# A change to a kernel

A Trainium2 kernel in raw Bass. Each change is traced through the code before it is run; then its result is given, and at the end why.

## The inputs

From the reference program:

~~~python
D_MODEL = 1024
BATCH = 1
SEQ = 1024
DEPTH = 1
N_HEADS = 8
HEAD_DIM = 64
N_KV_HEADS = 2
GROUP = N_HEADS // N_KV_HEADS
ATTN_WIDTH = N_HEADS * HEAD_DIM
KV_WIDTH = 2 * N_KV_HEADS * HEAD_DIM
N_NSA_BRANCHES = 3
CMP_BLOCK = 32
CMP_STRIDE = 16
CMP_HIDDEN = 64
SEL_BLOCK = 64
SEL_TOP_N = 16
WINDOW = 512
Q_BLOCK = 128
POOL_GROUPS = 4
POOL_GROUP_DIM = 128
POOL_WIDTH = POOL_GROUPS * POOL_GROUP_DIM
POOL_WINDOWS = (2, 4, 8, 16)
N_MIXERS = 2
D_FF = 4 * D_MODEL
IN_WIDTH = ATTN_WIDTH + N_NSA_BRANCHES * KV_WIDTH + N_NSA_BRANCHES * N_HEADS + POOL_WIDTH + N_MIXERS * D_MODEL
EPS = 1e-6
NEG = -1e30
FORCE = 1e6
kernel_name = "nsa_pool_gated_hybrid"
_drawn_inputs = setup_inputs
def setup_inputs(seed: int = 0) -> dict:
    key = jax.random.key(seed)
    ks = jax.random.split(key, 16)
    def nrm(k, shape, fan_in):
        return jax.random.normal(k, shape, jnp.float32) * (fan_in ** -0.5)
    def gain(k, shape):
        return 1.0 + 0.02 * jax.random.normal(k, shape, jnp.float32)
    return {
        "x": jax.random.normal(ks[0], (BATCH, SEQ, D_MODEL), jnp.float32),
        "norm1_g": gain(ks[1], (DEPTH, D_MODEL)),
        "w_in": nrm(ks[2], (DEPTH, D_MODEL, IN_WIDTH), D_MODEL),
        "cmp_pe": 0.02 * jax.random.normal(ks[3], (DEPTH, 2, CMP_BLOCK, HEAD_DIM), jnp.float32),
        "cmp_w1": nrm(ks[4], (DEPTH, 2, CMP_BLOCK, HEAD_DIM, CMP_HIDDEN), CMP_BLOCK * HEAD_DIM),
        "cmp_w2": nrm(ks[5], (DEPTH, 2, CMP_HIDDEN, HEAD_DIM), CMP_HIDDEN),
        "w_attn_proj": nrm(ks[6], (DEPTH, ATTN_WIDTH, D_MODEL), ATTN_WIDTH),
        "w_pool": nrm(ks[7], (DEPTH, POOL_GROUPS, POOL_GROUP_DIM, POOL_GROUP_DIM), POOL_GROUP_DIM),
        "pool_scale": gain(ks[8], (DEPTH, POOL_WIDTH)),
        "w_pool_proj": nrm(ks[9], (DEPTH, POOL_WIDTH, D_MODEL), POOL_WIDTH),
        "w_out": nrm(ks[10], (DEPTH, D_MODEL, D_MODEL), D_MODEL),
        "norm2_g": gain(ks[11], (DEPTH, D_MODEL)),
        "w_ff1": nrm(ks[12], (DEPTH, D_MODEL, D_FF), D_MODEL),
        "w_ff2": nrm(ks[13], (DEPTH, D_FF, D_MODEL), D_FF),
        "final_g": gain(ks[14], (D_MODEL,)),
    }
def setup_inputs(seed=0):
    import zlib
    import numpy as np
    out = dict(_drawn_inputs(seed))
    spreads = {}
    factors = {'norm1_g': 4.742,
     'cmp_pe': 200.0,
     'pool_scale': 18.338,
     'norm2_g': 13.312,
     'final_g': 23.653}
    for name, (base, spread) in spreads.items():
        noise = np.random.default_rng([zlib.crc32(name.encode()), seed]).standard_normal(out[name].shape)
        drawn = base * np.exp(spread * noise) if base else spread * noise
        out[name] = __import__('jax').numpy.asarray(drawn.astype(out[name].dtype))
    for name, factor in factors.items():
        out[name] = (out[name] * factor).astype(out[name].dtype)
    return out
~~~

## The kernel

This version passes the check below. Parts that the changes do not touch are left out, as marked.

~~~python
import concourse.bass as bass
from concourse import mybir
from contextlib import ExitStack
def hybrid_trunk(nc, x, norm1_g, w_in, cmp_pe, cmp_w1, cmp_w2, w_attn_proj, w_pool, pool_scale,
                 w_pool_proj, w_out, norm2_g, w_ff1, w_ff2, final_g, out):
    f32 = mybir.dt.float32
    f32r = mybir.dt.float32r
    ALU = mybir.AluOpType
    ACT = mybir.ActivationFunctionType
    P = 128
    S, D = x.shape[1], x.shape[2]
    KT = D // P
    TT = S // P
    HALF = 512
    FF = w_ff1.shape[2]
    HEADS, HD, GROUPS = 8, 64, 2
    GR = HEADS // GROUPS
# ... lines 18 to 21 left out
    EPS = 1e-6
# ... lines 23 to 29 left out
    NZ = N1
# ... lines 31 to 36 left out
    FIN_STEP = KT + 1
    M_KHID, M_VHID, M_CMP, M_POOL, M_VS, M_GATE, M_VW, N_MISC = 3, 5, 6, 14, 15, 17, 18, 19
    GELU_C = 0.7978845608028654
    w_in_u = w_in[0].rearrange("(k p) n -> p k n", p=P)
# ... lines 41 to 46 left out
    with ctx:
        def sem(name):
            return ctx.enter_context(nc.semaphore(name))
# ... lines 50 to 57 left out
        def place(name, shape, dt=f32):
            off = cursor[0]
            cursor[0] += size_of(shape)
            assert cursor[0] <= END, (name, cursor[0] - END)
            return nc.alloc_sbuf_tensor_at(name, shape, dt, offset=off)
        wraw = place("wraw", [P, 2, KT, P])
        whi = place("whi", [P, 2, KT, P], f32r)
        wlo = place("wlo", [P, 2, KT, P], f32r)
        ahi = place("ahi", [P, KT, S], f32r)
        alo = place("alo", [P, KT, S], f32r)
        ident = place("ident", [P, P])
        ones = place("ones", [P, P])
        gcol = place("gcol", [P, KT + 4])
        g2, psc = gcol[:, 0:KT], gcol[:, KT:]
# ... lines 72 to 77 stand in the diff
        mx = place("mx", [P, 2, GR, 3])
        nb = place("nb", [P, 2, GR, 3])
# ... lines 80 to 86 stand in the diff
        vS = place("vS", [P, TT, GROUPS, 2 * HD], f32r)
        vW = place("vW", [P, TT, GROUPS, 2 * HD], f32r)
# ... lines 89 to 119 left out
        xt = place("xt", [P, TT, D])
# ... lines 121 to 125 left out
        assert after_x == QUERIES and cursor[0] <= STAGE
        cursor[0] = STAGE
# ... lines 128 to 133 stand in the diff
        tB = place("tB", [P, PAD + S])
        icnt = place("icnt", [P, 4, PAD])
        wp = place("wp", [P, 4, P])
        gate_t = place("gate_t", [P, TT * NG])
        assert cursor[0] <= after_x
# ... lines 139 to 149 left out
        cursor[0] = ARENA
# ... lines 151 to 176 left out
        cursor[0] = ARENA
        gfb = place("gfb", [P, D])
        sqo = place("sqo", [P, D])
        ost = place("ost", [P, 2, D])
        psU = ctx.enter_context(nc.psum_tensor("psU", [P, 4, HALF], f32))
        psX = ctx.enter_context(nc.psum_tensor("psX", [P, 4, HALF], f32))
        psS0 = psU[:, 0:2, :].rearrange("p b n -> p (b n)")
        psS1 = psU[:, 2:4, :].rearrange("p b n -> p (b n)")
        proj = nc.dram_tensor("proj_scratch", [N1 * P, S], f32).ap()
        oscr = nc.dram_tensor("attn_scratch", [HEADS * HD, S], f32).ap()
        zscr = nc.dram_tensor("gate_scratch", [2 * D, S], f32).ap()
        x_in = [sem(f"x_in{t}") for t in range(TT)]
        const_in, gain_t, gain_ready = sem("const_in"), sem("gain_t"), sem("gain_ready")
        w_raw = [sem("w_raw0"), sem("w_raw1")]
        w_hi, w_lo = sem("w_hi"), sem("w_lo")
        u_done = sem("u_done")
# ... lines 193 to 200 stand in the diff
        gate_in, vs_in, vw_in, ks_in, kw_in = sem("gate_in"), sem("vs_in"), sem("vw_in"), sem("ks_in"), sem("kw_in")
        icnt_ready, pad_ready = sem("icnt_ready"), sem("pad_ready")
# ... lines 203 to 220 left out
        res = [sem("res0"), sem("res1")]
        relu = [sem("relu0"), sem("relu1")]
# ... lines 223 to 232 stand in the diff
        def proj_col(n):
            return O_POOL + P * n if n < U_GATE else O_GATE if n == U_GATE else O_GATE - 6 * P + P * (n - U_KC) if n < U_Q \
                else P * (n - U_Q)
# ... lines 236 to 257 left out
        def fin_bank(t):
            return (psU if t >= 6 else psX)[:, 2 * (t % 2):2 * (t % 2) + 2].rearrange("p b n -> p (b n)")
        def turn_bank(t, q):
            return (psX[:, q], psX[:, 2 + q], psU[:, 2 + q])[t % 3]
        block = ctx.enter_context(nc.Block())
        @block.sync
        def _(sp):
            def load(n, src, slot):
# ... lines 266 to 283 stand in the diff
            sp.dma_start(pet[:], cmp_pe[0].rearrange("b (j l) d -> j b (l d)", l=2)).then_inc(cw_in, 16)
            def load_unit(n):
                if n < N1:
                    load(n, w_in_u[:, :, bass.ds(proj_col(n), P)], n % 2)
                elif n < N3:
                    q = n - NZ
                    load(n, w_in_u[:, :, bass.ds(O_MERGE + (q % 2) * D + (q // 2) * P, P)], n % 2)
                else:
                    load_ab(n, n % 2, n - N3)
            def load_parts(n, slot, low, high):
                sp.wait_ge(w_hi, n - 1)
                sp.wait_ge(w_lo, n - 1)
                sp.dma_start(wraw[:, slot, 0:4], low).then_inc(w_raw[slot], 16)
                sp.dma_start(wraw[:, slot, 4:8], high).then_inc(w_raw[slot], 16)
            def load_ab(n, slot, m):
                load_parts(n, slot, w_ap_u[:, :, bass.ds(P * m, P)], w_pp_u[:, :, bass.ds(P * m, P)])
# ... lines 300 to 386 left out
            def load_x(t, peeled, slot):
                if not peeled:
                    sp.wait_ge(xr_t, t - 1)
                sp.dma_start(xr[:, slot], x[0, bass.ds(P * t, P), :]).then_inc(xr_in[slot], 16)
# ... lines 391 to 430 left out
            def store_out(t):
                sp.wait_ge(fin_o, t + 1)
                sp.dma_start(out[0, t * P:(t + 1) * P, :], ost[:, t % 2]).then_inc(st_out[t % 2], 16)
            for i in range(HALVES):
                m = i % KT
                load(NL + i, w_ff2_u[:, KT * (ROUNDS - 1):KT * ROUNDS, m * P:(m + 1) * P], (NL + i) % 2)
                if i == 3:
                    sp.wait_ge(u_done, 2 * NL)
                    sp.dma_start(gfb[:], final_g.partition_broadcast(P)).then_inc(gf_in, 16)
# ... lines 440 to 446 left out
        def _(pool):
# ... lines 448 to 450 left out
                ins.then_inc(chain_p, 1)
                pool.wait_ge(chain_p, count[0])
# ... lines 453 to 470 stand in the diff
                      allow_small_or_imprecise_dtypes=True)
            link(pool.iota(TC[:], pattern=[[-P, TT], [CSTRIDE, CP]], base=CBLOCK - 1, channel_multiplier=-1,
# ... lines 473 to 494 left out
            pool.memset(chid[:, :, :, NCMP:CP], 0.0).then_inc(consts, 1)
            for n in range(NZ + 2, N3):
                pool.wait_ge(w_hi, n + 1)
                pool.wait_ge(p_ready, GR * (n - NZ - 1) + 1)
                pool.wait_ge(w_lo, n)
                nc.gpsimd.tensor_tensor(wlo[:, n % 2], wraw[:, n % 2], whi[:, n % 2].bitcast(f32), ALU.subtract).then_inc(w_lo, 1)
            for m in range(KT):
                for h in range(2):
# ... lines 503 to 505 left out
                    if m == 0:
                        pool.tensor_tensor(sqa[:, h * HALF:(h + 1) * HALF], xs, xs, ALU.mult).then_inc(sq_sum, 1)
                    else:
                        link(pool.tensor_tensor(sqt[:], xs, xs, ALU.mult))
                        pool.wait_ge(sq_sum, s)
                        pool.tensor_tensor(sqa[:, h * HALF:(h + 1) * HALF], sqa[:, h * HALF:(h + 1) * HALF], sqt[:],
                                           ALU.add).then_inc(sq_sum, 1)
# ... lines 513 to 551 stand in the diff
                nc.scalar.activation(cz[:, 0:GROUPS * NCMP], cv[:, 0:GROUPS * NCMP], ACT.Tanh, scale=GELU_C).then_inc(gelu_tanh, 1)
            def value_hi(s, vt, q):
                act.wait_ge(misc, s)
                ps = psX[:, (s - 1) % 4].rearrange("p (t g d) -> p t g d", t=4, g=GROUPS)
                nc.scalar.activation(vt[:, 4 * q:4 * q + 4, :, 0:HD], ps, ACT.Copy).then_inc(v_hi, 1)
            def key_hi(dst, src, s):
                act.wait_ge(s, 32)
                nc.scalar.activation(dst[:], src[:], ACT.Copy).then_inc(k_hi, 1)
            def query_hi(it):
                act.wait_ge(q_in[it % 2], 32 * (it // 2 + 1))
                if it >= 2:
# ... lines 563 to 569 stand in the diff
                evac_proj(n, n % 2, slice(n, n + 1), 16 * (n // 2) if n >= 2 else None)
                if n == 8:
# ... lines 572 to 578 left out
                if n == 12:
                    act.wait_ge(misc, M_GATE)
                    nc.scalar.activation(gate_t[:], psX[:, (M_GATE - 1) % 4, 0:TT * NG], ACT.Tanh, scale=0.5).then_inc(gate_tanh, 1)
# ... lines 582 to 585 left out
            def exponentials(it, r, k):
# ... lines 587 to 590 left out
                nc.scalar.activation(PB[it % 2][:, r, lo:hi], PB[it % 2][:, r, lo:hi], ACT.Exp,
                                     scale=2.0 ** -(g * GR + r + 1), bias=nb[:, it % 2, r, k:k + 1],
                                     accum_out=esum[:, it % 2, r, k:k + 1]).then_inc(exp_done, 1)
            def prob_hi(B, kind):
# ... lines 595 to 598 left out
                nc.scalar.activation(pth[0:rows, B % 2], psX[0:rows, B % 2], ACT.Copy).then_inc(pt_hi, 1)
            def out_half(it):
# ... lines 601 to 603 left out
                nc.scalar.activation(otmp[:], psX[HD:P, 2], ACT.Copy).then_inc(o_half, 1)
            def gate_hi(q, h):
                act.wait_ge(u_done, 2 * (NZ + q) + h + 1)
                if q:
                    act.wait_ge(st_z[h], 16 * q)
                nc.scalar.activation(zst[:, h], psX[:, 3], ACT.Tanh, scale=0.5).then_inc(z_ready, 1)
# ... lines 610 to 635 left out
            def part_hi(dst, src):
                nc.scalar.activation(dst, src, ACT.Copy).then_inc(yo_hi, 1)
# ... lines 638 to 647 left out
            def mixed(m, u):
                act.wait_ge(xr_t, m + 1)
                nc.scalar.activation(xT[:, 0:4, bass.ds(P * m, P)],
                                     psX[:, 2 * u].rearrange("p (k t) -> p k t", k=4), ACT.Copy).then_inc(xT_a, 1)
                for h in range(2):
                    act.wait_ge(c_sum, 2 * m + h + 1)
                    nc.scalar.activation(ahi[:, bass.ds(m, 1), h * HALF:(h + 1) * HALF], ct[:, h:h + 1], ACT.Copy,
                                         scale=0.5).then_inc(c_hi, 1)
# ... lines 656 to 660 left out
            def out_evac(m):
                for h in range(2):
                    act.wait_ge(res[h], m + 1)
                    nc.scalar.activation(h2hi[:, bass.ds(m, 1), h * HALF:(h + 1) * HALF], xT[:, bass.ds(m, 1), h * HALF:(h + 1) * HALF],
                                         ACT.Copy, scale=g2[:, bass.ds(m, 1)]).then_inc(h2_hi, 1)
# ... lines 666 to 670 left out
            def up_evac(n, u, s, t):
                for h in range(2):
                    act.wait_ge(u_done, 2 * n + h + 1)
                    nc.scalar.activation(rel[:, h], psU[:, 2 * u + h], ACT.Relu).then_inc(relu[h], 1)
                for h in range(2):
                    act.wait_ge(rsq_ready, s + h + 1)
                    nc.scalar.activation(ahi[:, bass.ds(t, 1), h * HALF:(h + 1) * HALF], rsq[:, h:h + 1], ACT.Copy).then_inc(hid_hi, 1)
            def up_round(r):
                with act.Fori(0, KT // 2) as j:
                    for u in range(2):
                        n = N5 + u
                        split_hi(n + 1 + 2 * j + 2 * KT * r, (n + 1) % 2, 16 * j + 16 * KT * r + raw_need(n + 1))
                        up_evac(n + 2 * j + 2 * KT * r, u, 2 * KT * r + 4 * j + 2 * u, 2 * j + u)
            with act.Fori(0, ROUNDS - 1) as r:
                up_round(r)
                n = N5 + KT
                with act.Fori(0, KT // 2) as j:
                    for u in range(2):
                        split_hi(n + u + 1 + 2 * j + 2 * KT * r, (n + u + 1) % 2,
                                 16 * j + 16 * KT * r + raw_need(n + u + 1))
            up_round(ROUNDS - 1)
            def square_f(t):
                act.wait_ge(fin_t, t + 1)
                if t:
# ... lines 695 to 702 stand in the diff
                    act.wait_ge(w_raw[n % 2], raw_need(n))
                    act.wait_ge(u_done, 2 * NL + i)
                    nc.scalar.activation(whi[:, n % 2], wraw[:, n % 2], ACT.Copy).then_inc(w_hi, 1)
                if FIN_STEP <= i < FIN_STEP + TT // 2:
                    square_f(i - FIN_STEP)
                    root_f(i - FIN_STEP)
# ... lines 709 to 714 left out
        def _(dve):
# ... lines 716 to 718 left out
                ins.then_inc(chain_v, 1)
                dve.wait_ge(chain_v, count[0])
# ... lines 721 to 740 stand in the diff
                    last = nc.vector.tensor_tensor(alo[:, 4 * q:4 * q + 4, t * P:(t + 1) * P],
# ... lines 742 to 762 stand in the diff
            step = [0]
            def wait_misc():
# ... lines 765 to 767 left out
            def pool_mix(k):
                cur, bufs = up[:, k], [tA, tB]
                for d in range(k + 1):
                    nxt = bufs[d % 2]
                    link(nc.vector.tensor_tensor(nxt[:, PAD:], cur[:, PAD:], cur[:, PAD - 2 ** d:PAD + S - 2 ** d], ALU.add))
                    cur = nxt
                dst = bufs[(k + 1) % 2]
                nc.vector.tensor_tensor(dst[:, PAD:2 * PAD], cur[:, PAD:2 * PAD], icnt[:, k], ALU.mult)
                link(nc.vector.tensor_scalar(dst[:, 2 * PAD:], cur[:, 2 * PAD:], 2.0 ** -(k + 1), None, ALU.mult))
                nc.vector.tensor_tensor(up[:, k, PAD:], dst[:, PAD:], up[:, k, PAD:], ALU.subtract).then_inc(pooled, 1)
                dve.wait_ge(pooled, k + 1)
            def take_y(s):
                k, h = s // 2, s % 2
                ps = wait_misc()
                nc.vector.tensor_scalar(yraw[:, k, h * HALF:(h + 1) * HALF], ps, psc[:, k:k + 1], None,
                                        ALU.mult).then_inc(misc_ev, 1)
# ... lines 784 to 792 left out
            def hidden(b):
# ... lines 794 to 797 left out
                nc.vector.tensor_tensor(cv[:, 0:n2], cv[:, 0:n2], cu[:, b, 0:n2], ALU.mult).then_inc(gelu_arg, 1)
                dve.wait_ge(gelu_tanh, b + 1)
                nc.vector.scalar_tensor_tensor(out=chid[:, b, :, 0:NCMP], in0=cz[:, 0:n2].rearrange("p (g c) -> p g c", g=GROUPS),
                                               scalar=1.0, in1=cu[:, b, 0:n2].rearrange("p (g c) -> p g c", g=GROUPS),
                                               op0=ALU.add, op1=ALU.mult).then_inc(misc_ev, 1)
            def compressed(b):
                ps = wait_misc()[:, 0:P]
                if b == 0:
                    link(nc.vector.tensor_scalar(kcs[:], ps, 0.5, None, ALU.mult))
# ... lines 807 to 809 left out
                else:
                    link(nc.vector.tensor_scalar(kcs[0:CP], ps[0:CP], 0.5, None, ALU.mult))
                    kv = kcs[0:CP].rearrange("c (g d) -> c g d", g=GROUPS)
                    link(nc.vector.tensor_copy(vC[:, :, 0:HD], kv))
                    nc.vector.tensor_tensor(vC[:, :, HD:], kv, vC[:, :, 0:HD].bitcast(f32), ALU.subtract).then_inc(misc_ev, 1)
            def query_lo(it):
# ... lines 816 to 822 stand in the diff
                evac_proj(n, n % 2, slice(n, n + 1), 16 * (n // 2) if n >= 2 else None)
                if n == 0:
# ... lines 825 to 835 left out
                if n == 7:
                    ps = wait_misc()
# ... lines 838 to 844 stand in the diff
                    hidden(1)
                if n == 10:
# ... lines 847 to 855 left out
                if n == 12:
                    wait_misc()
                    dve.wait_ge(gate_tanh, 1)
                    link(nc.vector.tensor_scalar(gates[:].rearrange("p t h b -> p (t h b)"), gate_t[:], 1.0, 0.5, ALU.add, ALU.mult))
                    nc.vector.tensor_scalar(gates[:, 0, :, 0:1], gates[:, 0, :, 0:1], cvalid[:, 0:1], None, ALU.mult).then_inc(misc_ev, 1)
# ... lines 861 to 864 left out
            def maxima(it, r):
# ... lines 866 to 870 left out
                if it == 1 and r == 0:
                    for slot in range(2):
                        dve.wait_ge(st_proj[slot], 16 * ((N1 + 1 - slot) // 2))
# ... lines 874 to 876 left out
                nc.vector.tensor_tensor_reduce(out=row[:, r, 0:a], in0=psS0[:, 0:a], in1=T1[:, S - a:S], scale=1.0, scalar=-3e38,
                                               op0=ALU.add, op1=ALU.max, accum_out=mx[:, it % 2, r, 0:1]).then_inc(m_slc, 1)
                dve.wait_ge(s_win, e + 1)
                nc.vector.tensor_tensor_reduce(out=row[:, r, a:b], in0=psS1[:, 0:b - a], in1=TW[:, (WIN_TILES + 1) * P - (b - a):],
                                               scale=1.0, scalar=-3e38, op0=ALU.add, op1=ALU.max, accum_out=mx[:, it % 2, r, 1:2])
                nc.vector.tensor_tensor_reduce(out=row[:, r, b:b + CP], in0=psS1[:, b - a:b - a + CP], in1=TC[:, i], scale=1.0,
                                               scalar=-3e38, op0=ALU.add, op1=ALU.max, accum_out=mx[:, it % 2, r, 2:3]).then_inc(m_win, 1)
                dve.wait_ge(m_win, e + 1)
                nc.vector.tensor_scalar(nb[:, it % 2, r], mx[:, it % 2, r], -2.0 ** -(head + 1), None, ALU.mult).then_inc(nb_ready, 1)
# ... lines 886 to 902 left out
            def out_sum(it):
# ... lines 904 to 906 left out
                nc.vector.tensor_tensor(ostg[:, it % 2], psX[0:HD, 2], otmp[:], ALU.add).then_inc(o_ready, 1)
# ... lines 908 to 934 left out
            dve.wait_ge(w_lo, N3)
# ... lines 936 to 945 left out
            def mix(n, m, u):
# ... lines 947 to 949 left out
                for h in range(2):
                    dve.wait_ge(u_done, 2 * n + h + 1)
# ... lines 952 to 954 left out
                    nc.vector.scalar_tensor_tensor(out=mt[:, 1], in0=mg[:, h, 1], scalar=1.0, in1=psU[:, 2 * h + 1], op0=ALU.add,
                                                   op1=ALU.mult).then_inc(ab_read, 1)
                    dve.wait_ge(ab_read, 2 * m + h + 1)
                    nc.vector.tensor_tensor(ct[:, h], mt[:, 0], mt[:, 1], ALU.add).then_inc(c_sum, 1)
# ... lines 959 to 973 left out
            def out_evac(n, u, m, s):
                for h in range(2):
                    dve.wait_ge(u_done, 2 * n + h + 1)
                    cols = slice(h * HALF, (h + 1) * HALF)
                    nc.vector.tensor_tensor(xT[:, bass.ds(m, 1), cols], psU[:, 2 * u + h:2 * u + h + 1],
                                            xT[:, bass.ds(m, 1), cols], ALU.add).then_inc(res[h], 1)
                for h in range(2):
                    cols = slice(h * HALF, (h + 1) * HALF)
                    dve.wait_ge(h2_hi, s + h + 1)
                    nc.vector.scalar_tensor_tensor(out=h2lo[:, bass.ds(m, 1), cols], in0=xT[:, bass.ds(m, 1), cols],
                                                   scalar=g2[:, bass.ds(m, 1)], in1=h2hi[:, bass.ds(m, 1), cols].bitcast(f32),
                                                   op0=ALU.mult, op1=ALU.subtract).then_inc(h2_lo, 1)
# ... lines 986 to 990 left out
            def up_evac(s, c, t):
                for h in range(2):
                    dve.wait_ge(relu[h], c + 1)
                    nc.vector.tensor_tensor(rsq[:, h], rel[:, h], rel[:, h], ALU.mult).then_inc(rsq_ready, 1)
                for h in range(2):
                    dve.wait_ge(hid_hi, s + h + 1)
                    nc.vector.tensor_tensor(alo[:, bass.ds(t, 1), h * HALF:(h + 1) * HALF], rsq[:, h:h + 1],
                                            ahi[:, bass.ds(t, 1), h * HALF:(h + 1) * HALF].bitcast(f32), ALU.subtract).then_inc(hid_lo, 1)
                dve.wait_ge(hid_lo, s + 2)
            def down_evac(n, u, m, s):
                for h in range(2):
                    cols = slice(h * HALF, (h + 1) * HALF)
                    dve.wait_ge(u_done, 2 * n + h + 1)
                    nc.vector.tensor_tensor(f2t[:, h], psU[:, 2 * u + h], r2[:, cols], ALU.mult).then_inc(mul_r2, 1)
                    dve.wait_ge(mul_r2, s + h + 1)
                    nc.vector.tensor_tensor(xT[:, bass.ds(m, 1), cols], xT[:, bass.ds(m, 1), cols], f2t[:, h:h + 1], ALU.add).then_inc(res[h], 1)
# ... lines 1007 to 1013 left out
            def mlp_round(r, first=False, last=False):
                with dve.Fori(0, KT // 2) as j:
                    for u in range(2):
                        n = N5 + u
                        split_lo(n + 1 + 2 * j + 2 * KT * r, (n + 1) % 2)
# ... lines 1019 to 1021 left out
                def down(j, peeled=False):
                    for u in range(2):
                        n = N5 + KT + u
                        split_lo(n + 1 + 2 * j + 2 * KT * r, (n + 1) % 2)
                        if first and peeled and u == 0:
                            norm2_factor()
                        down_evac(n + 2 * j + 2 * KT * r, u, 2 * j + u, 2 * KT * r + 4 * j + 2 * u)
                if first:
                    down(0, peeled=True)
                with dve.Fori(1 if first else 0, KT // 2) as j:
                    down(j)
            mlp_round(0, first=True)
# ... lines 1034 to 1042 stand in the diff
                dve.wait_ge(fin_r, t + 1)
                if t >= 2:
                    dve.wait_ge(st_out[t % 2], 16 * (t // 2))
                nc.vector.scalar_tensor_tensor(out=ost[:, t % 2], in0=fin_bank(t), scalar=rstd[:, t:t + 1], in1=gfb[:],
                                               op0=ALU.mult, op1=ALU.mult).then_inc(fin_o, 1)
            for i in range(HALVES):
                m, h = i % KT, i // KT
                cols = slice(h * HALF, (h + 1) * HALF)
                if i + 1 < HALVES:
                    split_lo(NL + i + 1, (NL + i + 1) % 2)
                dve.wait_ge(u_done, 2 * NL + i + 1)
                nc.vector.tensor_tensor(f2t[:, i % 2], psU[:, i % 4], r2[:, cols], ALU.mult).then_inc(mul_r2, 1)
                dve.wait_ge(mul_r2, 2 * KT * (ROUNDS - 1) + i + 1)
                nc.vector.tensor_tensor(xT[:, m, cols], xT[:, m, cols], f2t[:, i % 2], ALU.add).then_inc(res[h], 1)
# ... lines 1057 to 1066 stand in the diff
        @block.tensor
        def _(pe):
            def three(ps, slot, k, w, hi, lo, cols, start, stop):
                nc.tensor.matmul(ps, whi[:, slot, w], hi[:, k, cols], start=start, stop=False)
                nc.tensor.matmul(ps, whi[:, slot, w], lo[:, k, cols], start=False, stop=False)
                return nc.tensor.matmul(ps, wlo[:, slot, w], hi[:, k, cols], start=False, stop=stop)
            def unit(n, slot, hi, lo, bank, before):
                pe.wait_ge(w_lo, n + 1)
                for h in range(2):
                    part(h, 0, KT, slot, hi, lo, bank, before)
            def part(h, k0, k1, slot, hi, lo, bank, before=None):
                for k in range(k0, k1):
                    if before:
                        before(h, k)
                    last = three(psU[:, bank + h], slot, k, k, hi, lo, slice(h * HALF, (h + 1) * HALF), k == 0, k == KT - 1)
# ... lines 1082 to 1102 stand in the diff
                        pe.wait_ge(h_lo, 4 * (h + 1))
                        if peeled >= 2:
                            pe.wait_ge(ev[h], n - 1)
                return before
# ... lines 1107 to 1113 left out
            def encodings():
                pe.wait_ge(cw_in, 64)
                b = bank()
                for br in range(2):
                    last = nc.tensor.transpose(b[:, br * J:(br + 1) * J], pet[:, br], ident[0:J, 0:J])
# ... lines 1119 to 1146 left out
            def value_turn(src, s, q):
# ... lines 1148 to 1150 left out
                for t in range(4):
                    last = nc.tensor.transpose(b[:, t * P:(t + 1) * P], src[:, (4 * q + t) * P:(4 * q + t + 1) * P], ident[:])
                last.then_inc(misc, 1)
            def gate_turn():
                pe.wait_ge(gate_in, 16)
                b = bank()
                for t in range(TT):
# ... lines 1158 to 1166 stand in the diff
                    encodings()
                if n == 7:
# ... lines 1169 to 1174 left out
                if n == 10:
                    compressed(1)
                    assert step[0] == M_CMP
# ... lines 1178 to 1180 left out
                if n == 11:
                    for s in range(4, 8):
                        pool_product(s // 2, s % 2)
                    assert step[0] == M_POOL
# ... lines 1185 to 1223 left out
            def values(it, B, kind, kb):
                g, i = ITER[it]
                first, final = B == first_block[it], B == first_block[it + 1] - 1
# ... lines 1227 to 1233 left out
            def gates(q, lo, hi):
                n, slot = NZ + q, (NZ + q) % 2
                for h, k in [divmod(c, KT) for c in range(lo, hi)]:
                    if h == 0 and k == 0:
                        pe.wait_ge(w_lo, n + 1)
# ... lines 1239 to 1241 left out
                    if k == KT - 1:
                        last.then_inc(u_done, 1)
# ... lines 1244 to 1274 left out
            def mixers(n, slot, m, t_slot, peeled):
# ... lines 1276 to 1286 left out
                pe.wait_ge(w_lo, n + 1)
# ... lines 1288 to 1290 left out
                def attention_part(h):
# ... lines 1292 to 1295 left out
                    last.then_inc(u_done, 1)
# ... lines 1297 to 1344 left out
            def norm2_sums():
                pe.wait_ge(sq_sum, 2 * KT)
                for h in range(2):
                    nc.tensor.matmul(psX[:, h], ones[:], sqa[:, h * HALF:(h + 1) * HALF], start=True, stop=True).then_inc(ms_done, 1)
# ... lines 1349 to 1362 left out
            def last_turn(t):
                pe.wait_ge(res[t // (TT // 2)], KT * (ROUNDS + 1))
                if 2 <= t < 6:
                    pe.wait_ge(fin_o, t - 1)
                for k in range(KT):
                    last = nc.tensor.transpose(fin_bank(t)[:, k * P:(k + 1) * P], xT[:, k, t * P:(t + 1) * P], ident[:])
                last.then_inc(fin_t, 1)
            for i in range(HALVES):
                h = i // KT
                pe.wait_ge(w_lo, NL + i + 1)
# ... lines 1373 to 1380 left out
                last.then_inc(u_done, 1)
# ... lines 1382 to 1406 left out
~~~

## The check

Each version is built for the chip and then run in the instruction-level simulator with its race detector on. The run must end, and the outputs must be finite and agree with the reference within bounds. A version can fail by a data race, a semaphore race, a deadlock, NaN or inf, wrong values, a read of memory that it has not written, or a refusal by the build. The simulator fills memory that was never written with NaN and refuses most reads of bytes that still belong to an earlier tile.

## Change 1, to the kernel above

~~~diff
--- before.py
+++ after.py
@@ -72,6 +72,7 @@
         qscale = place("qscale", [P, N1])
         ssum = place("ssum", [P, TT])
         msq = place("msq", [P, TT])
+        epsb = place("epsb", [P, 1])
         rstd = place("rstd", [P, TT])
         gates = place("gates", [P, TT, HEADS, 3])
         cvalid = place("cvalid", [P, 1])
@@ -80,7 +81,6 @@
         esum = place("esum", [P, 2, GR, 3])
         rs = place("rs", [P, 2, GR, 3])
         ARENA = cursor[0]
-        assert ARENA % HALF == 0
         kS = place("kS", [P, GROUPS, S], f32r)
         kW = place("kW", [P, GROUPS, S], f32r)
         kC = place("kC", [P, GROUPS, CP], f32r)
@@ -128,6 +128,7 @@
         g1b = place("g1b", [P, D])
         sqj = place("sqj", [P, D])
         grow = place("grow", [KT + 4, P])
+        g1row = place("g1row", [1, D])
         cursor[0] = REGION
         up = place("up", [P, 4, PAD + S])
         tA = place("tA", [P, PAD + S])
@@ -193,8 +194,9 @@
         ev = [sem("ev0"), sem("ev1")]
         consts = sem("consts")
         chain_p, chain_v = sem("chain_p"), sem("chain_v")
-        ss_ready, ms_ready, rms_ready, rstd_ready = sem("ss_ready"), sem("ms_ready"), sem("rms_ready"), sem("rstd_ready")
-        g1_in, xg_ready = sem("g1_in"), sem("xg_ready")
+        ss_ready, rms_ready, rstd_ready = sem("ss_ready"), sem("rms_ready"), sem("rstd_ready")
+        root_table = sem("root_table")
+        g1_in, g1_ps, g1_ready = sem("g1_in"), sem("g1_ps"), sem("g1_ready")
         xs_ready, xt_ready, h_hi, h_lo = sem("xs_ready"), sem("xt_ready"), sem("h_hi"), sem("h_lo")
         st_proj = [sem("st_proj0"), sem("st_proj1")]
         u_in, pool_w_in, pooled = sem("u_in"), sem("pool_w_in"), sem("pooled")
@@ -223,10 +225,9 @@
         h2_hi, h2_lo = sem("h2_hi"), sem("h2_lo")
         sq_sum, ms_done, r2_ready, mul_r2 = sem("sq_sum"), sem("ms_done"), sem("r2_ready"), sem("mul_r2")
         rsq_ready, hid_hi, hid_lo = sem("rsq_ready"), sem("hid_hi"), sem("hid_lo")
-        gf_in, fin_t, fin_ss, fin_ms, fin_rms, fin_r, fin_o = (sem("gf_in"), sem("fin_t"), sem("fin_ss"),
-                                                             sem("fin_ms"), sem("fin_rms"), sem("fin_r"), sem("fin_o"))
+        gf_in, fin_t, fin_ss, fin_rms, fin_r, fin_o = (sem("gf_in"), sem("fin_t"), sem("fin_ss"),
+                                                             sem("fin_rms"), sem("fin_r"), sem("fin_o"))
         st_out = [sem("st_out0"), sem("st_out1")]
-        BY_POOL = tuple(range(1, TT))
         def raw_need(n):
             twice = [c for c in range(N3, N4 + 1) if c <= n and c % 2 == n % 2]
             return 16 * (n // 2 + 1) + 16 * len(twice)
@@ -266,18 +267,16 @@
                 sp.wait_ge(w_hi, n - 1)
                 sp.wait_ge(w_lo, n - 1)
                 sp.dma_start(wraw[:, slot], src).then_inc(w_raw[slot], 16)
-            for t in range(2):
-                sp.dma_start(xt[:, t, :], x[0, t * P:(t + 1) * P, :]).then_inc(x_in[t], 16)
-            sp.dma_start(g1b[:], norm1_g.partition_broadcast(P)).then_inc(g1_in, 16)
-            for t in range(2, 4):
+            sp.dma_start(g1row[:], norm1_g).then_inc(g1_in, 16)
+            for t in range(TT // 2):
                 sp.dma_start(xt[:, t, :], x[0, t * P:(t + 1) * P, :]).then_inc(x_in[t], 16)
             sp.dma_start(wraw[:, 0], w_in_u[:, :, bass.ds(proj_col(0), P)]).then_inc(w_raw[0], 16)
-            for t in range(4, TT):
+            for t in range(TT // 2, TT):
                 sp.dma_start(xt[:, t, :], x[0, t * P:(t + 1) * P, :]).then_inc(x_in[t], 16)
+            sp.dma_start(wraw[:, 1], w_in_u[:, :, bass.ds(proj_col(1), P)]).then_inc(w_raw[1], 16)
             for lo, src in ((0, norm2_g), (KT, pool_scale)):
                 gain_rows = src[0].rearrange("(k p) -> k p", p=P)
                 sp.dma_start(grow[lo:lo + gain_rows.shape[0]], gain_rows).then_inc(const_in, 16)
-            sp.dma_start(wraw[:, 1], w_in_u[:, :, bass.ds(proj_col(1), P)]).then_inc(w_raw[1], 16)
             sp.dma_start(cw1[:], cmp_w1[0].rearrange("b (j l) d h -> (l d) b j h", l=2)).then_inc(cw_in, 16)
             sp.dma_start(cw2[:, :, 0:HD], cmp_w2[0].rearrange("b h e -> h b e")).then_inc(cw_in, 16)
             sp.dma_start(cw2[:, :, HD:], cmp_w2[0].rearrange("b h e -> h b e")).then_inc(cw_in, 16)
@@ -453,18 +452,15 @@
             link(pool.memset(ident[:], 0.0))
             link(pool.affine_select(out=ident[:], in_=ident[:], compare_op=ALU.not_equal, fill=1.0, base=0,
                                     pattern=[[-1, P]], channel_multiplier=1))
-            pool.memset(ones[:], 1.0)
+            pool.memset(epsb[:], EPS)
+            pool.memset(ones[:], 1.0).then_inc(consts, 1)
             link(pool.memset(qscale[:], 1.0))
             for j in range(4):
                 for side in range(2):
                     last = pool.memset(qscale[side * HD:(side + 1) * HD, U_Q + j:U_Q + j + 1],
                                        2.0 ** (2 * j + side + 1) * HD ** -0.5)
             last.then_inc(consts, 1)
-            pool.wait_ge(consts, 1)
-            pool.wait_ge(g1_in, 16)
-            for t in BY_POOL:
-                pool.wait_ge(ss_ready, t + 1)
-                nc.gpsimd.tensor_tensor(xt[:, t, :], xt[:, t, :], g1b[:], ALU.mult).then_inc(xg_ready, 1)
+            pool.wait_ge(consts, 2)
             pool.iota(T1[:], pattern=[[1, S]], base=-(S - P), channel_multiplier=-1,
                       allow_small_or_imprecise_dtypes=True)
             pool.iota(TW[:], pattern=[[1, (WIN_TILES + 1) * P]], base=-WIN_TILES * P, channel_multiplier=-1,
@@ -513,39 +509,58 @@
                         pool.wait_ge(sq_sum, s + 1)
         @block.scalar
         def _(act):
-            def split_hi(n, slot, raw_count, first=False):
+            def split_hi(n, slot, raw_count, first=False, used=None):
                 act.wait_ge(w_raw[slot], raw_count)
                 if not first:
-                    act.wait_ge(u_done, 2 * (n - 1))
+                    act.wait_ge(u_done, 2 * (n - 1) if used is None else used)
                 nc.scalar.activation(whi[:, slot], wraw[:, slot], ACT.Copy).then_inc(w_hi, 1)
+            def square(t):
+                act.wait_ge(x_in[t], 16)
+                if t:
+                    act.wait_ge(ss_ready, t)
+                else:
+                    act.wait_ge(root_table, 1)
+                nc.scalar.activation(sqj[:], xt[:, t, :], ACT.Square, accum_out=ssum[:, t:t + 1]).then_inc(ss_ready, 1)
             def root(t):
-                act.wait_ge(ms_ready, t + 1)
-                nc.scalar.activation(msq[:, t:t + 1], msq[:, t:t + 1], ACT.Sqrt).then_inc(rms_ready, 1)
+                act.wait_ge(ss_ready, t + 1)
+                nc.scalar.activation(msq[:, t:t + 1], ssum[:, t:t + 1], ACT.Sqrt, scale=1.0 / D, bias=epsb[:]).then_inc(rms_ready, 1)
             def h_high(t):
                 act.wait_ge(xt_ready, t + 1)
                 for q in range(2):
                     nc.scalar.activation(ahi[:, 4 * q:4 * q + 4, t * P:(t + 1) * P],
                                          turn_bank(t, q).rearrange("p (k t) -> p k t", k=4), ACT.Copy).then_inc(h_hi, 1)
-            for t in range(TT):
-                act.wait_ge(x_in[t], 16)
-                if t:
-                    act.wait_ge(ss_ready, t)
-                nc.scalar.activation(sqj[:], xt[:, t, :], ACT.Square, accum_out=ssum[:, t:t + 1]).then_inc(ss_ready, 1)
-                if t >= 1:
-                    root(t - 1)
-                if t == 2:
-                    split_hi(0, 0, 16, first=True)
-                if t >= 3:
-                    h_high(t - 3)
-            root(TT - 1)
-            for t in range(TT - 3, TT):
+            act.wait_ge(consts, 1)
+            nc.scalar.activation(sqj[:, 0:1], ones[:, 0:1], ACT.Sqrt).then_inc(root_table, 1)
+            act.wait_ge(g1_ps, 1)
+            nc.scalar.activation(g1b[:], psU[:, 0:2].rearrange("p b n -> p (b n)"), ACT.Copy).then_inc(g1_ready, 1)
+            for t in range(3):
+                square(t)
+                root(t)
+            h_high(0)
+            square(3)
+            root(3)
+            h_high(1)
+            split_hi(0, 0, 16, first=True)
+            h_high(2)
+            square(4)
+            root(4)
+            h_high(3)
+            square(5)
+            root(5)
+            split_hi(1, 1, 16, first=True)
+            square(6)
+            root(6)
+            h_high(4)
+            square(7)
+            root(7)
+            for t in range(5, TT):
                 h_high(t)
             def evac_proj(n, slot, col, reuse=None):
                 act.wait_ge(u_done, 2 * n + 1)
                 if reuse is not None:
                     act.wait_ge(st_proj[slot], reuse)
                 nc.scalar.activation(stage[:, slot, 0:HALF], psU[:, 2 * slot], ACT.Copy, scale=qscale[:, col]).then_inc(ev[0], 1)
-            act.wait_ge(consts, 1)
+            act.wait_ge(consts, 2)
             act.wait_ge(xs_ready, TT)
             def gelu_tanh_of(b):
                 act.wait_ge(gelu_arg, b + 1)
@@ -563,7 +578,8 @@
                     act.wait_ge(s_win, GR * (it - 1))
                 nc.scalar.activation(qh[:, it % 2], qraw[:, it % 2], ACT.Copy).then_inc(q_hi, 1)
             for n in range(N1):
-                split_hi(n + 1, (n + 1) % 2, raw_need(n + 1), first=(n == 0))
+                if n:
+                    split_hi(n + 1, (n + 1) % 2, raw_need(n + 1), used=3 if n == 1 else None)
                 if n == N1 - 1:
                     query_hi(0)
                     query_hi(1)
@@ -695,8 +711,8 @@
                     act.wait_ge(fin_ss, t)
                 nc.scalar.activation(sqo[:], fin_bank(t), ACT.Square, accum_out=ssum[:, t:t + 1]).then_inc(fin_ss, 1)
             def root_f(t):
-                act.wait_ge(fin_ms, t + 1)
-                nc.scalar.activation(msq[:, t:t + 1], msq[:, t:t + 1], ACT.Sqrt).then_inc(fin_rms, 1)
+                act.wait_ge(fin_ss, t + 1)
+                nc.scalar.activation(msq[:, t:t + 1], ssum[:, t:t + 1], ACT.Sqrt, scale=1.0 / D, bias=epsb[:]).then_inc(fin_rms, 1)
             for i in range(HALVES):
                 if i + 1 < HALVES:
                     n = NL + i + 1
@@ -721,20 +737,12 @@
             def split_lo(n, slot):
                 dve.wait_ge(w_hi, n + 1)
                 nc.vector.tensor_tensor(wlo[:, slot], wraw[:, slot], whi[:, slot].bitcast(f32), ALU.subtract).then_inc(w_lo, 1)
-            def mean_sq(t):
-                dve.wait_ge(ss_ready, t + 1)
-                nc.vector.tensor_scalar(msq[:, t:t + 1], ssum[:, t:t + 1], 1.0 / D, EPS, ALU.mult, ALU.add).then_inc(ms_ready, 1)
             def normalize(t):
                 dve.wait_ge(rms_ready, t + 1)
                 nc.vector.reciprocal(rstd[:, t:t + 1], msq[:, t:t + 1]).then_inc(rstd_ready, 1)
                 dve.wait_ge(rstd_ready, t + 1)
-                if t in BY_POOL:
-                    dve.wait_ge(xg_ready, BY_POOL.index(t) + 1)
-                    nc.vector.tensor_scalar(xt[:, t, :], xt[:, t, :], rstd[:, t:t + 1], None, ALU.mult).then_inc(xs_ready, 1)
-                else:
-                    dve.wait_ge(g1_in, 16)
-                    nc.vector.scalar_tensor_tensor(out=xt[:, t, :], in0=xt[:, t, :], scalar=rstd[:, t:t + 1], in1=g1b[:],
-                                                   op0=ALU.mult, op1=ALU.mult).then_inc(xs_ready, 1)
+                nc.vector.scalar_tensor_tensor(out=xt[:, t, :], in0=xt[:, t, :], scalar=rstd[:, t:t + 1], in1=g1b[:],
+                                               op0=ALU.mult, op1=ALU.mult).then_inc(xs_ready, 1)
             def h_low(t):
                 for q in range(2):
                     dve.wait_ge(h_hi, 2 * t + q + 1)
@@ -742,21 +750,29 @@
                                                    turn_bank(t, q).rearrange("p (k t) -> p k t", k=4),
                                                    ahi[:, 4 * q:4 * q + 4, t * P:(t + 1) * P].bitcast(f32), ALU.subtract)
                 last.then_inc(h_lo, 1)
-            mean_sq(0)
-            for t in range(TT):
-                if t + 1 < TT:
-                    mean_sq(t + 1)
+            dve.wait_ge(consts, 2)
+            dve.wait_ge(g1_ready, 1)
+            for t in range(3):
                 normalize(t)
-                if t == 2:
-                    split_lo(0, 0)
-                if t >= 2:
-                    h_low(t - 2)
+            h_low(0)
+            normalize(3)
+            h_low(1)
+            h_low(2)
+            split_lo(0, 0)
+            h_low(3)
+            normalize(4)
+            normalize(5)
+            h_low(4)
+            split_lo(1, 1)
+            normalize(6)
+            h_low(5)
+            normalize(7)
             dve.wait_ge(gain_t, 1)
             nc.vector.tensor_copy(gcol[:], psU[:, 1, 0:KT + 4]).then_inc(gain_ready, 1)
-            h_low(TT - 2)
-            h_low(TT - 1)
+            h_low(6)
+            h_low(7)
             def evac_proj(n, slot, col, reuse=None):
-                dve.wait_ge(u_done, 2 * n + 2)
+                dve.wait_ge(u_done, 2 * n + 2 if n else 3)
                 if reuse is not None:
                     dve.wait_ge(st_proj[slot], reuse)
                 nc.vector.tensor_scalar(stage[:, slot, HALF:], psU[:, 2 * slot + 1], qscale[:, col], None, ALU.mult).then_inc(ev[1], 1)
@@ -816,7 +832,8 @@
                 dve.wait_ge(q_hi, it + 1)
                 nc.vector.tensor_tensor(ql[:, it % 2], qraw[:, it % 2], qh[:, it % 2].bitcast(f32), ALU.subtract).then_inc(q_lo, 1)
             for n in range(N1):
-                split_lo(n + 1, (n + 1) % 2)
+                if n:
+                    split_lo(n + 1, (n + 1) % 2)
                 if n == N1 - 1:
                     query_lo(0)
                     query_lo(1)
@@ -838,7 +855,7 @@
                     nc.vector.tensor_copy(cb[:], ps[0:HD, 0:2]).then_inc(misc_ev, 1)
                     pool_mix(3)
                 if n == 8:
-                    dve.wait_ge(consts, 2)
+                    dve.wait_ge(consts, 3)
                     hidden(0)
                 if n == 9:
                     compressed(0)
@@ -1034,9 +1051,6 @@
             with dve.Fori(1, ROUNDS - 1) as r:
                 mlp_round(r)
             mlp_round(ROUNDS - 1, last=True)
-            def mean_f(t):
-                dve.wait_ge(fin_ss, t + 1)
-                nc.vector.tensor_scalar(msq[:, t:t + 1], ssum[:, t:t + 1], 1.0 / D, EPS, ALU.mult, ALU.add).then_inc(fin_ms, 1)
             def result(t):
                 dve.wait_ge(fin_rms, t + 1)
                 nc.vector.reciprocal(rstd[:, t:t + 1], msq[:, t:t + 1]).then_inc(fin_r, 1)
@@ -1057,10 +1071,8 @@
                 if i == FIN_STEP:
                     dve.wait_ge(gf_in, 16)
                 if FIN_STEP <= i < FIN_STEP + TT // 2:
-                    mean_f(i - FIN_STEP)
                     result(i - FIN_STEP)
             for t in range(TT // 2, TT):
-                mean_f(t)
                 if t > TT // 2:
                     result(t - 1)
             result(TT - 1)
@@ -1082,21 +1094,34 @@
                 if k1 == KT:
                     last.then_inc(u_done, 1)
             pe.wait_ge(consts, 1)
-            FILL = {TT - 3: (0, 2), TT - 2: (2, 4), TT - 1: (4, KT)}
-            for t in range(TT):
+            pe.wait_ge(g1_in, 16)
+            for h in range(2):
+                last = nc.tensor.matmul(psU[:, h], ones[0:1, :], g1row[:, h * HALF:(h + 1) * HALF], start=True, stop=True)
+            last.then_inc(g1_ps, 1)
+            def turn_x(t):
                 pe.wait_ge(xs_ready, t + 1)
                 if t >= 3:
                     pe.wait_ge(h_lo, t - 2)
                 for k in range(KT):
                     last = nc.tensor.transpose(turn_bank(t, k // 4)[:, (k % 4) * P:(k % 4 + 1) * P], xt[:, t, k * P:(k + 1) * P], ident[:])
                 last.then_inc(xt_ready, 1)
-                if t == TT - 3:
-                    pe.wait_ge(const_in, 32)
-                    nc.tensor.transpose(psU[:, 1, 0:KT + 4], grow[:], ident[0:KT + 4, 0:KT + 4]).then_inc(gain_t, 1)
-                if t in FILL:
-                    pe.wait_ge(w_lo, 1)
-                    pe.wait_ge(h_lo, TT // 2)
-                    part(0, *FILL[t], 0, ahi, alo, 0)
+            for t in range(TT // 2):
+                turn_x(t)
+            pe.wait_ge(w_lo, 1)
+            pe.wait_ge(h_lo, TT // 2)
+            part(0, 0, 2, 0, ahi, alo, 0)
+            turn_x(4)
+            part(0, 2, 4, 0, ahi, alo, 0)
+            turn_x(5)
+            pe.wait_ge(const_in, 32)
+            nc.tensor.transpose(psU[:, 1, 0:KT + 4], grow[:], ident[0:KT + 4, 0:KT + 4]).then_inc(gain_t, 1)
+            part(0, 4, KT, 0, ahi, alo, 0)
+            turn_x(6)
+            pe.wait_ge(w_lo, 2)
+            pe.wait_ge(h_lo, 6)
+            part(0, 0, 2, 1, ahi, alo, 2)
+            turn_x(7)
+            part(0, 2, KT, 1, ahi, alo, 2)
             def proj_before(n, peeled):
                 def before(h, k):
                     if k == 0:
@@ -1158,9 +1183,9 @@
                     last = nc.tensor.transpose(b[:, t * NG:(t + 1) * NG], gtd[:, t * P:(t + 1) * P], ident[0:NG, 0:NG])
                 last.then_inc(misc, 1)
             for n in range(N1):
-                if n == 0:
+                if n < 2:
                     pe.wait_ge(gain_ready, 1)
-                    part(1, 0, KT, 0, ahi, alo, 0, proj_before(n, n))
+                    part(1, 0, KT, n, ahi, alo, 2 * n, proj_before(n, n))
                 else:
                     unit(n, n % 2, ahi, alo, 2 * (n % 2), proj_before(n, n))
                 if n == 6:
~~~

### Trace

1. The hunks in order.
- `epsb` [P,1] is added before `ARENA`, and the `ARENA % HALF` assert goes.
- `g1row` [1,D] is placed after `grow`.
- Semaphores: `ms_ready`, `xg_ready` and `fin_ms` go, and with them the tuple `BY_POOL`; `root_table`, `g1_ps` and `g1_ready` come.
- Sync: `g1row` replaces the broadcast load of `g1b`; `wraw[:, 1]` loads before the gain rows.
- Pool: `ones` now increments `consts`, so qscale makes 2 and chid 3; the multiply of `xt` goes.
- Scalar: `square`, `root` with scale and bias, a hand-written order, `split_hi(1)` early, `used=3`.
- `root_f` changes likewise; `mean_f` and `mean_sq` go.
- Vector: hand order, `split_lo(1)` early, first evacuation waits 3.
- PE: the g1 broadcast into psU 0,1; `turn_x`; half 0 of unit 1 is done early in psU bank 2; `n < 2` takes `part(1, ...)`.

2. `consts`. Pool issues `link`ed ident work, `memset(epsb)`, `memset(ones).then_inc(consts, 1)`, then qscale with `last.then_inc(consts, 1)`, then `pool.wait_ge(consts, 2)`, and later chid. Value 1 covers ident, epsb and ones: the Trainium skill says each Q7 core begins an instruction after its own share of the one before, and completion joins all eight cores, so ones done means epsb done. PE waits 1 and reads ident and ones. Scalar waits 1 before ones and epsb, then 2 before its qscale evacuations. Vector waits 2 at its start and 3 before chid. All increments come from one engine, so no foreign increment can meet a wait.

3. The g1 path. Sync loads `g1row[:]` from `norm1_g`, shape [1,1024], 16 on `g1_in`. PE waits 16 and runs two matmuls `ones[0:1, :]` by `g1row[:, h*512...]`: K=1, M=128, N=512, float32, one bank each, start and stop both set. The product is 1.0 times g1 on every partition. `last.then_inc(g1_ps, 1)` sits on the second; matmuls complete in order by the Trainium skill. Scalar waits 1, copies psU banks 0,1 into `g1b` and increments `g1_ready`; Vector waits for that before `normalize(0)`. Operands are legal: PE reads SBUF and writes PSUM, Scalar reads PSUM.
Does a later PE write to bank 0 collide with the Scalar read? `part(0, 0, 2, 0, ...)` waits `h_lo >= 4`, which Vector increments only after passing `g1_ready`. Closed; `turn_x(2)` uses banks 2,3.

4. Squares and roots. The warm-up Sqrt writes `sqj[:, 0:1]` and increments `root_table`; `square(0)` waits 1. `square(t)` waits `ss_ready >= t`, `root(t)` waits t+1 and reads `ssum` with bias `epsb`. The value is sqrt(ssum/D + EPS), what the old pair computed. Vector waits `rms_ready >= t+1`, takes the reciprocal, and multiplies `xt` in place by rstd and g1b. Square's read of `xt` precedes root, so the overwrite is ordered. `sqj` stays on one engine with a wait between writes.

5. Deadlock, by walking three queues. Scalar finishes root 0..2, so Vector normalizes 0..2 and PE turns 0..2. `h_high(0)` needs `xt_ready` 1, met. Vector `h_low(0)` needs `h_hi` 2, then `normalize(3)` needs root 3, which Scalar reaches directly. `turn_x(3)` needs `xs_ready` 4 and `h_lo` 1, met. Scalar does `h_high(1)`, `split_hi(0)`, `h_high(2)`, square and root 4, `h_high(3)` on `xt_ready` 4. Vector does h_low 1 and 2, `split_lo(0)`, `h_low(3)`, giving `h_lo` 4 and `w_lo` 1; PE fills two k of unit 0.
`turn_x(4)` needs `xs_ready` 5 (`normalize(4)`, root 4 done) and `h_lo` 2. Scalar runs root 5, `split_hi(1)`, root 6, then `h_high(4)` on `xt_ready` 5. `turn_x(5)` needs `xs_ready` 6, which Vector reaches before `h_low(4)`. Vector continues with `h_low(4)`, `split_lo(1)`, `normalize(6)`. `h_low(5)` needs `h_hi` 12: Scalar does root 7, then `h_high(5)`, with `xt_ready` 6 met.
`turn_x(6)` needs `xs_ready` 7, available. PE then waits `w_lo` 2 and `h_lo` 6, both given by Vector without needing turn 6. `turn_x(7)` needs `xs_ready` 8; `normalize(7)` follows `h_low(5)`. `gain_t` precedes `turn_x(6)` on PE, so Vector's wait is met. The last h_high and h_low follow. No cycle.

6. Bank reuse. Turns 0,3,6 use psX 0,1; 1,4,7 use psX 2,3; 2,5 use psU 2,3. `turn_x(t)` waits `h_lo >= t-2`, the evacuation of t-3; h_low(t) also follows both h_high(t) copies. Does unit 1's early half in psU bank 2 meet turn 5 still being read? `pe.wait_ge(h_lo, 6)` includes h_low(5), the last reader. Closed. The gain transpose writes bank 1 while unit 0 accumulates in bank 0: different banks, so no has_written bits are lost. `part(1, ...)` for unit 0 waits `gain_ready` before rewriting bank 1.

7. `u_done`. The order becomes unit 0 half 0 (1), unit 1 half 0 (2), unit 0 half 1 (3), unit 1 half 1 (4); unit n>=2 ends at 2n+2. Scalar evacuates unit 0 at 1 and unit 1 at 3, which is later than its needed 2. Vector evacuates unit 0 at 3 and unit 1 at 4. Does `split_hi(2)` overwrite slot 0 too soon? It waits `used=3`, the end of unit 0. `split_hi(3)` waits 4, the end of unit 1; n=2k beyond is unchanged. The Scalar and Vector loops skip n=0, since `w_hi` and `w_lo` already stand at 2. Unit 2 waits `w_lo` 3 and `ev[h]` 1, as `peeled >= 2` writes `n - 1`. Inputs: h=0 needs turns 0..3, h=1 has `h_lo` 8 from `proj_before`. Closed.

8. Reloading `wraw` still waits on `w_hi` and `w_lo` at n-1, so unit 2 waits for split 0. `w_raw[1]` stands at 16 when `split_hi(1)` waits for 16.

9. The removed Pool waits. T1, TW and TC may now be written before the squares finish. Do they share bytes with `g1b`, `sqj` or `xt`? Their placements are left out. For `xt` the old waits would not protect transposes 4 to 7 either, so a separate order must exist for tiles in REGION. For `g1b` and `sqj` the printed lines do not decide.

10. Space and aliasing. `g1row` spans 4 KiB past `grow`, at STAGE+8704 bytes onward if `size_of` adds no padding; which later tiles lie there is left out. PE reads it very early, before any projection. An unwaited load such as `cw1` sharing those bytes would be a race, but its place is left out. `epsb` shifts `ARENA` by a few bytes; float32 stays aligned, and the removed assert is the only printed use of the 512 multiple. `stage` over `g1b`/`sqj`, if shared, is ordered for Scalar by `act.wait_ge(xs_ready, TT)` and for Vector by its wait for `u_done` 3, which PE sends after `turn_x(7)` has waited for `xs_ready` 8.

11. Tail. `square_f` increments `fin_ss`, `root_f` waits t+1, `result` waits `fin_rms` t+1. `msq` and `ssum` are last touched in the opening. The second tail loop gives results 4..6 and then `result(TT - 1)`. No printed line still names a removed semaphore.

12. Weighing. Every printed wait and count closes. The riskiest new access is unit 1's early accumulation in psU bank 2, closed by `pe.wait_ge(h_lo, 6)`, together with the reordered `u_done`, closed by `used=3` and `2 * n + 2 if n else 3`. What remains is unseen placement around `g1row` and the mask tiles. The forecast is a pass.

Verdict before the run: it passes the check (chance of passing: 77 in 100).

### Result

The version passed the check. It also gave the right result on a Trainium2 chip.

## Why change 1 passed

A near version failed with a data race:

~~~text
RaceCondition: Single-core race (core 0)
READ(qscale_57) without proper synchronization with prior op WRITE(qscale_57) which is Pool instruction #10, but this READ is only synchronized with Pool instructions through #9.
Prior Instruction I-823 :  PL Memset out=[dt.float32@qscale_57_set:[[15, 128], [1, 15]]] mode=Const constant=1065353216  update:S[chain_p]++1
[cut]
~~~

From that version to this one:

~~~diff
--- before.py
+++ after.py
@@ -751,4 +751,5 @@
                                                    ahi[:, 4 * q:4 * q + 4, t * P:(t + 1) * P].bitcast(f32), ALU.subtract)
                 last.then_inc(h_lo, 1)
+            dve.wait_ge(consts, 2)
             dve.wait_ge(g1_ready, 1)
             for t in range(3):
~~~

Change 1 deletes the `xg_ready` handshake. In the starting kernel Pool multiplied tiles 1 to 7 only after `pool.wait_ge(consts, 1)`, which there counted the last `qscale` memset. Vector's `dve.wait_ge(xg_ready, ...)` therefore ordered Vector's later reads of `qscale` behind that memset as a side effect. PE's `pe.wait_ge(consts, 1)` did so too, through `h_hi` and `u_done`.

Change 1 also makes `consts` 1 mean that `ones` is written and moves `qscale` to 2. Scalar's `act.wait_ge(consts, 1)` and PE's `pe.wait_ge(consts, 1)` then pass nothing about `qscale` to Vector through `g1_ready`, `h_hi` or `u_done`. Scalar's `act.wait_ge(consts, 2)` stands after all its `h_high` calls, too late for the chain into Vector's unit-0 `evac_proj`. The added `dve.wait_ge(consts, 2)` supplies the order directly.

The near version differs by that one line. Its message names WRITE(`qscale_57`), Pool instruction #10: a Memset of 1065353216 (1.0 in float32) updating `chain_p`, so `link(pool.memset(qscale[:], 1.0))`. Synchronization reached only #9, likely the `ones` memset. The reader is cut from the message; it is likely Vector's `evac_proj`, the printed Vector read of `qscale`.

The deciding rule comes from the message: a read needs a synchronized path to the write. The code shows which wait gives it. The version also gave the right result on a chip.

The trace in hindsight. The forecast was right. Step 2 held the deciding wait, "Vector waits 2 at its start", but only listed it: it did not say that `xg_ready` had carried `qscale`'s order before, or that no other path reaches Vector. Step 12 ranked the psU bank 2 accumulation and the `u_done` order as riskiest instead.

Steps 9 and 10 rested on left-out placements, of T1, TW and TC and of the tiles near `g1row`; step 9's "a separate order must exist" is inference. The pass settles for the simulator that those doubts bring no reported race; which lines order them stays unprinted.

To carry over. When a handshake between two engines is removed or a shared semaphore's counts are renumbered, list every buffer the old wait ordered as a side effect, here `qscale`, and find for each reading engine the wait that now covers its write.
